# FFN stage: adding the down-projection products into the residual, divided between the Vector engine and a Scalar-copy plus GpSimd-add path

A Trainium2 kernel in raw Bass, reviewed for correctness before it was run.

## The reference

~~~python
import jax, jax.numpy as jnp
from jax import lax
import numpy as np
D_MODEL = 1024
BATCH = 1
SEQ = 1024
DEPTH = 1
DEC_BATCH = 8
DEC_SEQ = 4
PAST_LEN = 4096
PAGE_SIZE = 128
N_HEADS = 8
HEAD_DIM = 64
N_KV_HEADS = 2
N_IDX_HEADS = 4
IDX_DIM = 64
CONV_DIM = 512
CONV_WIDTH = 3
D_FF = 2816
N_META = 16
TOPK_MAX = 256
TOPK_FRACTION = 4
Q_BLOCK = 128
ROPE_THETA = 500000.0
ROPE_FRACTION = 4
NORM_EPS = 1e-6
kernel_name = "dsa_shortconv_gated_hybrid_step"
def _split_points():
    sizes = [N_HEADS * HEAD_DIM, N_KV_HEADS * HEAD_DIM, N_KV_HEADS * HEAD_DIM,
             N_IDX_HEADS * IDX_DIM, IDX_DIM, N_IDX_HEADS,
             CONV_DIM, CONV_DIM, CONV_DIM, D_MODEL, D_MODEL]
    pts, acc = [], 0
    for s in sizes[:-1]:
        acc += s
        pts.append(acc)
    return pts
def _proj_width():
    return (N_HEADS * HEAD_DIM + 2 * N_KV_HEADS * HEAD_DIM + N_IDX_HEADS * IDX_DIM + IDX_DIM
            + N_IDX_HEADS + 3 * CONV_DIM + 2 * D_MODEL)
def rms_norm(x, g):
    x32 = x.astype(jnp.float32)
    r = lax.rsqrt(jnp.mean(x32 * x32, axis=-1, keepdims=True) + NORM_EPS)
    return (x32 * r).astype(x.dtype) * g
def partial_rope(x, pos):
    rot = x.shape[-1] // ROPE_FRACTION
    half = rot // 2
    inv = jnp.power(ROPE_THETA, -jnp.arange(half, dtype=jnp.float32) * 2.0 / rot)
    ang = pos.astype(jnp.float32)[:, None] * inv[None, :]
    cos = jnp.cos(ang)[:, None, :].astype(x.dtype)
    sin = jnp.sin(ang)[:, None, :].astype(x.dtype)
    x1, x2, xp = x[..., :half], x[..., half:rot], x[..., rot:]
    return jnp.concatenate([x1 * cos - x2 * sin, x2 * cos + x1 * sin, xp], axis=-1)
def causal_dwconv(u, prev, w):
    T = u.shape[1]
    full = jnp.concatenate([prev.astype(u.dtype), u], axis=1)
    out = full[:, 0:T] * w[0]
    for j in range(1, CONV_WIDTH):
        out = out + full[:, j:j + T] * w[j]
    return out, full[:, T:]
def indexer_scores(qi, wi, ki):
    s = jax.nn.relu(jnp.einsum('bqhd,bsd->bqhs', qi, ki))
    return jnp.einsum('bqhs,bqh->bqs', s, wi).astype(jnp.float32)
def sparse_attend(q, k_sel, v_sel, valid):
    Bn, Q = q.shape[0], q.shape[1]
    qg = q.reshape(Bn, Q, N_KV_HEADS, N_HEADS // N_KV_HEADS, HEAD_DIM)
    logits = jnp.einsum('bqngd,bqsnd->bqngs', qg, k_sel).astype(jnp.float32) * (HEAD_DIM ** -0.5)
    logits = jnp.where(valid[:, :, None, None, :], logits, -jnp.inf)
    p = jax.nn.softmax(logits, axis=-1).astype(v_sel.dtype)
    o = jnp.einsum('bqngs,bqsnd->bqngd', p, v_sel)
    return o.reshape(Bn, Q, N_HEADS * HEAD_DIM)
def make_prompt_attend(T, k_top):
    def attend(q, k, v, qi, ki, wi):
        Bn = q.shape[0]
        n_blk = -(-T // Q_BLOCK)
        pad = n_blk * Q_BLOCK - T
        def blocks(a):
            a = jnp.pad(a, [(0, 0), (0, pad)] + [(0, 0)] * (a.ndim - 2))
            return jnp.moveaxis(a.reshape((Bn, n_blk, Q_BLOCK) + a.shape[2:]), 1, 0)
        qpos = jnp.arange(n_blk * Q_BLOCK).reshape(n_blk, Q_BLOCK)
        kpos = jnp.arange(T)
        bidx = jnp.arange(Bn)[:, None, None]
        def one_block(xs):
            qb, qib, wib, qp = xs
            scores = indexer_scores(qib, wib, ki)
            scores = jnp.where(kpos[None, None, :] <= qp[None, :, None], scores, -jnp.inf)
            vals, idx = lax.top_k(scores, k_top)
            return sparse_attend(qb, k[bidx, idx], v[bidx, idx], jnp.isfinite(vals))
        out = lax.map(one_block, (blocks(q), blocks(qi), blocks(wi), qpos))
        return jnp.moveaxis(out, 0, 1).reshape(Bn, n_blk * Q_BLOCK, -1)[:, :T]
    return attend
def make_sample_attend(cache_k_l, cache_v_l, cache_kidx_l, page_table, k_top):
    def attend(q, k, v, qi, ki, wi):
        Bn, DS = q.shape[0], q.shape[1]
        L = PAST_LEN + DS
        ki_past = cache_kidx_l[page_table].reshape(Bn, PAST_LEN, IDX_DIM).astype(ki.dtype)
        ki_all = jnp.concatenate([ki_past, ki], axis=1)
        scores = indexer_scores(qi, wi, ki_all)
        qpos = PAST_LEN + jnp.arange(DS)
        kpos = jnp.arange(L)
        scores = jnp.where(kpos[None, None, :] <= qpos[None, :, None], scores, -jnp.inf)
        vals, idx = lax.top_k(scores, k_top)
        bidx = jnp.arange(Bn)[:, None, None]
        past_i = jnp.minimum(idx, PAST_LEN - 1)
        phys = page_table[bidx, past_i // PAGE_SIZE]
        off = past_i % PAGE_SIZE
        new_i = jnp.clip(idx - PAST_LEN, 0, DS - 1)
        is_new = (idx >= PAST_LEN)[..., None, None]
        k_sel = jnp.where(is_new, k[bidx, new_i], cache_k_l[phys, off].astype(k.dtype))
        v_sel = jnp.where(is_new, v[bidx, new_i], cache_v_l[phys, off].astype(v.dtype))
        return sparse_attend(q, k_sel, v_sel, jnp.isfinite(vals))
    return attend
def trunk_layer(x, pos, attend, conv_prev, ffn_prev, w_in, w_pa, w_pb, w_o, conv_w,
                norm1, norm2, ffn_up, ffn_conv_w, ffn_down):
    Bn, T, _ = x.shape
    hn = rms_norm(x, norm1)
    proj = hn @ w_in
    q, k, v, qi, ki, wi, cb, cc, cx, ga, gb = jnp.split(proj, _split_points(), axis=-1)
    q = partial_rope(q.reshape(Bn, T, N_HEADS, HEAD_DIM), pos)
    k = partial_rope(k.reshape(Bn, T, N_KV_HEADS, HEAD_DIM), pos)
    v = v.reshape(Bn, T, N_KV_HEADS, HEAD_DIM)
    qi = partial_rope(qi.reshape(Bn, T, N_IDX_HEADS, IDX_DIM), pos)
    ki = partial_rope(ki[:, :, None, :], pos)[:, :, 0, :]
    wi = wi * ((N_IDX_HEADS * IDX_DIM) ** -0.5)
    a = attend(q, k, v, qi, ki, wi)
    u, conv_new = causal_dwconv(cc * cx, conv_prev, conv_w)
    b = cb * u
    mixed = jax.nn.sigmoid(ga) * (a @ w_pa) + jax.nn.sigmoid(gb) * (b @ w_pb)
    x = x + mixed @ w_o
    hn2 = rms_norm(x, norm2)
    ua, ub = jnp.split(hn2 @ ffn_up, 2, axis=-1)
    ua_c, ffn_new = causal_dwconv(ua, ffn_prev, ffn_conv_w)
    x = x + (jax.nn.silu(ua_c) * ub) @ ffn_down
    return x, k, v, ki, conv_new, ffn_new
def setup_inputs(seed: int = 0) -> dict:
    key = jax.random.key(seed)
    ks = jax.random.split(key, 24)
    n_pages = PAST_LEN // PAGE_SIZE
    n_used = DEC_BATCH * n_pages
    n_pool = n_used + n_used // 4
    f32 = jnp.float32
    nrm = lambda k, shp, s: jax.random.normal(k, shp, f32) * s
    page_table = jax.random.permutation(ks[0], n_pool)[:n_used].reshape(DEC_BATCH, n_pages).astype(jnp.int32)
    return {
        "x_prompt": nrm(ks[1], (BATCH, SEQ, D_MODEL), 1.0),
        "x_sample": nrm(ks[2], (DEC_BATCH, DEC_SEQ, D_MODEL), 1.0),
        "cache_k": nrm(ks[3], (DEPTH, n_pool, PAGE_SIZE, N_KV_HEADS, HEAD_DIM), 1.0),
        "cache_v": nrm(ks[4], (DEPTH, n_pool, PAGE_SIZE, N_KV_HEADS, HEAD_DIM), 1.0),
        "cache_kidx": nrm(ks[5], (DEPTH, n_pool, PAGE_SIZE, IDX_DIM), 1.0),
        "state_conv": nrm(ks[6], (DEPTH, DEC_BATCH, CONV_WIDTH - 1, CONV_DIM), 1.0),
        "state_ffn_conv": nrm(ks[7], (DEPTH, DEC_BATCH, CONV_WIDTH - 1, D_FF), 1.0),
        "page_table": page_table,
        "meta_tokens": nrm(ks[8], (N_META, D_MODEL), 1.0),
        "w_in": nrm(ks[9], (DEPTH, D_MODEL, _proj_width()), D_MODEL ** -0.5),
        "w_pa": nrm(ks[10], (DEPTH, N_HEADS * HEAD_DIM, D_MODEL), (N_HEADS * HEAD_DIM) ** -0.5),
        "w_pb": nrm(ks[11], (DEPTH, CONV_DIM, D_MODEL), CONV_DIM ** -0.5),
        "w_o": nrm(ks[12], (DEPTH, D_MODEL, D_MODEL), D_MODEL ** -0.5),
        "conv_w": nrm(ks[13], (DEPTH, CONV_WIDTH, CONV_DIM), CONV_WIDTH ** -0.5),
        "norm1": 1.0 + nrm(ks[14], (DEPTH, D_MODEL), 0.01),
        "norm2": 1.0 + nrm(ks[15], (DEPTH, D_MODEL), 0.01),
        "ffn_up": nrm(ks[16], (DEPTH, D_MODEL, 2 * D_FF), D_MODEL ** -0.5),
        "ffn_conv_w": nrm(ks[17], (DEPTH, CONV_WIDTH, D_FF), CONV_WIDTH ** -0.5),
        "ffn_down": nrm(ks[18], (DEPTH, D_FF, D_MODEL), D_FF ** -0.5),
        "norm_final": 1.0 + nrm(ks[19], (D_MODEL,), 0.01),
    }
def reference(x_prompt, x_sample, cache_k, cache_v, cache_kidx, state_conv, state_ffn_conv, page_table,
              meta_tokens, w_in, w_pa, w_pb, w_o, conv_w, norm1, norm2, ffn_up, ffn_conv_w, ffn_down,
              norm_final):
    Bp = x_prompt.shape[0]
    T_p = SEQ + N_META
    k_top_p = min(TOPK_MAX, T_p // TOPK_FRACTION)
    k_top_s = min(TOPK_MAX, (PAST_LEN + DEC_SEQ) // TOPK_FRACTION)
    pos_p = jnp.arange(T_p)
    pos_s = PAST_LEN + jnp.arange(DEC_SEQ)
    meta = jnp.broadcast_to(meta_tokens[None].astype(x_prompt.dtype), (Bp, N_META, D_MODEL))
    h_p = jnp.concatenate([meta, x_prompt], axis=1)
    h_s = x_sample
    prompt_attend = make_prompt_attend(T_p, k_top_p)
    kp, vp, kip, cp, fp = [], [], [], [], []
    ksm, vsm, kism, csm, fsm = [], [], [], [], []
    for l in range(DEPTH):
        weights = (w_in[l], w_pa[l], w_pb[l], w_o[l], conv_w[l], norm1[l], norm2[l],
                   ffn_up[l], ffn_conv_w[l], ffn_down[l])
        zc = jnp.zeros((Bp, CONV_WIDTH - 1, CONV_DIM), h_p.dtype)
        zf = jnp.zeros((Bp, CONV_WIDTH - 1, D_FF), h_p.dtype)
        h_p, k1, v1, ki1, c1, f1 = trunk_layer(h_p, pos_p, prompt_attend, zc, zf, *weights)
        sample_attend = make_sample_attend(cache_k[l], cache_v[l], cache_kidx[l], page_table, k_top_s)
        h_s, k2, v2, ki2, c2, f2 = trunk_layer(h_s, pos_s, sample_attend, state_conv[l],
                                               state_ffn_conv[l], *weights)
        kp.append(k1); vp.append(v1); kip.append(ki1); cp.append(c1); fp.append(f1)
        ksm.append(k2); vsm.append(v2); kism.append(ki2); csm.append(c2); fsm.append(f2)
    y_prompt = rms_norm(h_p, norm_final)[:, N_META:]
    y_sample = rms_norm(h_s, norm_final)
    return (y_prompt, y_sample,
            jnp.stack(kp), jnp.stack(vp), jnp.stack(kip), jnp.stack(cp), jnp.stack(fp),
            jnp.stack(ksm), jnp.stack(vsm), jnp.stack(kism), jnp.stack(csm), jnp.stack(fsm))
_drawn_inputs = setup_inputs
def setup_inputs(seed=0):
    import zlib
    import numpy as np
    out = dict(_drawn_inputs(seed))
    spreads = {}
    factors = {'norm1': 4.08,
     'norm2': 32.346,
     'norm_final': 32.218,
     'cache_k': 4.153,
     'cache_v': 4.668,
     'cache_kidx': 4.337}
    for name, (base, spread) in spreads.items():
        noise = np.random.default_rng([zlib.crc32(name.encode()), seed]).standard_normal(out[name].shape)
        drawn = base * np.exp(spread * noise) if base else spread * noise
        out[name] = __import__('jax').numpy.asarray(drawn.astype(out[name].dtype))
    for name, factor in factors.items():
        out[name] = (out[name] * factor).astype(out[name].dtype)
    return out
~~~

## The kernel before

This version passed the check below.

Parts that the change does not touch are left out, as marked.

~~~python
import numpy as np
import concourse.bass as bass
from concourse import mybir
from contextlib import ExitStack
F32 = mybir.dt.float32
F32R = mybir.dt.float32r
BF16 = mybir.dt.bfloat16
U8 = mybir.dt.uint8
I32 = mybir.dt.int32
U32 = mybir.dt.uint32
ACT = mybir.ActivationFunctionType
ALU = mybir.AluOpType
AX = mybir.AxisListType
D = 1024
SEQ = 1024
META = 16
TP = SEQ + META
NB, DS = 8, 4
NS = NB * DS
PAST, PAGE = 4096, 128
NPAGES = PAST // PAGE
NPOOL = NB * NPAGES * 5 // 4
TOK = TP + NS
CH = 358
TW = 3 * CH
KB = D // 128
H, HD, NKV, G = 8, 64, 2, 4
NIH = 4
CD = 512
CB = CD // 128
FF = 2816
FB = FF // 128
EPS = 1e-6
TOPK = 256
SM = HD ** -0.5
NEG = -3.0e38
BIG = 1.0e30
QC, KC, VC, QIC, KIC, WIC = 0, 512, 640, 768, 1024, 1088
CBC, CCC, CXC, GAC, GBC = 1092, 1604, 2116, 2628, 3652
PW = 4676
NT = 9
ROWS = [128] * 8 + [TOK - 1024]
QROWS = [128] * 8 + [TP - 1024]
NK = [min(128 * (i + 1), TP) for i in range(NT)]
QB0 = TOPK // 128
SOFF = {}
# ... lines 47 to 50 left out
SW = _o
MOFF = []
# ... lines 53 to 56 left out
MW = _o
SQ = PAST // 4
SSW = SQ + NS
NSEL = NT - QB0 + 1
RUN = 8
GATHER = 128 * RUN
NGA = PAST // GATHER
PPG = GATHER // PAGE
GRP = 512
NGRP = PAST // GRP
BASE = 16640
CONSTS = {}
CONST_W = 0
# ... lines 70 to 73 left out
SBUF_END = 229368
class Map:
    R0 = BASE
    R1 = R0 + KB * TW * 4
    W = R1 + 2 * KB * TW * 4
    C = W + 9 * 4096
    R2 = C + 33 * 512
    END = SBUF_END
    TOTAL = END // 32 * 32 - 4320
# ... lines 83 to 93 left out
class Sems:
    def __init__(self, nc, ctx, stage):
        self.nc, self.ctx, self.stage = nc, ctx, stage
    def __call__(self, name):
        return self.nc.alloc_semaphore(f"{self.stage}_{name}")
# ... lines 99 to 117 left out
class Core:
    def __init__(self, nc, ins, outs):
        self.nc, self.i, self.o = nc, ins, outs
        self.ps = nc.alloc_psum_tensor("ps", [128, 8, 512], F32)
# ... lines 122 to 149 left out
        self.xsave = nc.dram_tensor("x_save", [128, KB * TW], F32)
        self.mixb = nc.dram_tensor("mix_b", [KB, 128, TW], F32)
        self.siga = nc.dram_tensor("sig_a", [KB, 128, TW], F32)
    def acc(self, s):
        return self.ps[:, 3 * s:3 * s + 3, 0:CH]
    def onerow(self, rows, n):
        return self.c["ones"][0:rows, 0:1].broadcast_to([rows, n])
    def flat(self, bank, n, rows=128):
        return self.ps[:].rearrange("p b c -> p (b c)")[0:rows, 512 * bank:512 * bank + n]
def tri(ap):
    return ap.rearrange("p (c n) -> p c n", c=3)
def split_product(pe, core, out_set, kblocks, wh, wl, bh, bl, rows=128, before=None):
# ... lines 162 to 213 left out
def x_rows(ins, t):
# ... lines 215 to 220 left out
    return [((0, own), xp[SEQ - own:SEQ]), ((own, own + NS), ins["x_sample"].rearrange("b s d -> (b s) d"))]
def load_stage(nc, core, ahead):
    r2 = At(nc, Map.R2, Map.END)
    rows = [r2(f"x_rows{s}", [128, D]) for s in range(3)]
# ... lines 225 to 231 left out
    with ExitStack() as ctx:
# ... lines 233 to 242 left out
        with nc.Block() as block:
# ... lines 244 to 310 left out
            def _(dve):
# ... lines 312 to 323 left out
                dve.wait_ge(own, 1)
                dve.tensor_reduce(page[:], picked[:].rearrange("p (m q) -> p m q", q=PPG), AX.X, ALU.add).then_inc(own, 1)
                dve.wait_ge(own, 2)
                dve.tensor_scalar(core.rows[:], page[:], float(PAGE // RUN), core.c["lane"], ALU.mult, ALU.add)
# ... lines 328 to 348 left out
def take_sums(dve, core, summed, taken):
# ... lines 350 to 352 left out
    dve.wait_ge(taken, 1)
def norm_stage(nc, core, which, name, ahead, total=None):
    r2 = At(nc, Map.R2, Map.TOTAL)
    y = [r2(f"{name}_y{k}", [128, TOK]) for k in range(KB)]
# ... lines 357 to 365 left out
    with nc.Block() as block:
        @block.tensor
        def _(pe):
# ... lines 369 to 376 left out
            ahead.w.product(pe, 0, 0, 0, m=ahead.m,
                            before=lambda k: pe.wait_ge(lo_odd if k % 2 else lo_even, k // 2 + 1)).then_inc(ahead.ready, 1)
        @block.scalar
        def _(act):
# ... lines 381 to 455 left out
EVERY = slice(0, 128)
WIDE = HD + NIH
# ... lines 458 to 468 left out
PA = KB // 2
# ... lines 470 to 532 left out
def index_stage(nc, core, hd, w, acc_ready, following):
# ... lines 534 to 544 left out
    with ExitStack() as ctx:
# ... lines 546 to 553 left out
        with nc.Block() as block:
# ... lines 555 to 629 left out
            def _(act):
                act.wait_ge(acc_ready, 1)
                act.activation(tri(raw[0][0:HD, :]), core.acc(0)[0:HD], ACT.Copy)
                act.activation(tri(wi_rows[HD:WIDE, :]), core.acc(0)[HD:WIDE], ACT.Copy).then_inc(raw_copied, 1)
                for u in (1, 2):
                    act.wait_ge(acc_ready, u + 1)
                    act.activation(tri(raw[u][:]), core.acc(u % 2), ACT.Copy).then_inc(raw_copied, 1)
                act.wait_ge(acc_ready, 4)
                scale = float((NIH * HD) ** -0.5)
# ... lines 639 to 657 left out
            def _(dve):
                for u in range(3):
# ... lines 660 to 663 left out
                    dve.wait_ge(acc_free_d, u + 1)
                    dve.tensor_tensor(rot[u], rot[u], tmp[0][:], ALU.add).then_inc(roped, 1)
                    dve.wait_ge(roped, u + 1)
                for u in range(3):
# ... lines 668 to 703 left out
            def _(pool):
# ... lines 705 to 708 left out
                for i, qb in enumerate(blocks):
# ... lines 710 to 712 left out
                    pool.affine_select(out=s, in_=s, compare_op=ALU.is_ge, fill=NEG, base=0,
                                       pattern=[[-1, k - 128 * qb]], channel_multiplier=1).then_inc(masked, 1)
def sample_index_stage(nc, core, hd, ahead):
    r = At(nc, hd.behind_scores, Map.END)
    ring = 8
# ... lines 718 to 820 left out
class Search:
    LINKS = 5 + NSEL - 1
# ... lines 823 to 894 left out
SEARCH_A = [1, 3, 5, 7, 9, 11]
def gate_stage(nc, core, hd, w):
# ... lines 897 to 907 left out
    with ExitStack() as ctx:
# ... lines 909 to 919 left out
        A = 3 * CB
        B = A + 3 * KB
# ... lines 922 to 961 left out
        with nc.Block() as block:
# ... lines 963 to 1050 left out
            def _(act):
                for n in range(A):
                    c, k = divmod(n, 3)
                    if k == 0:
                        act.wait_ge(ready, n + 1)
                        after(act, cx_ok, c)
                        act.activation(tri(cc), core.acc(n % 2), ACT.Copy).then_inc(free_a, 1)
                    if k == 2:
                        act.wait_ge(b_ok, c + 1)
# ... lines 1060 to 1062 left out
                with act.Fori(0, pairs) as i:
                    for part in range(6):
                        n, k, jj = A + 6 * i + part, part % 3, part // 3
                        if k == 0:
                            act.wait_ge(ready, n + 1)
                            act.wait_ge(free_d, 2 * CB + 2 * i + jj)
                            act.activation(tri(sg), core.acc(part % 2), ACT.Sigmoid).then_inc(free_a, 1)
                        if k == 2:
                            act.wait_ge(ready, n + 1)
                            act.wait_ge(sig_stored[jj], 16 * i + 1)
                            act.activation(tri(sa[jj]), core.acc(part % 2), ACT.Sigmoid).then_inc(free_a, 1)
                        w.hi(act, n + 3, k, 16 * (CB + 2 * i + jj + 2), ready)
                        row = act.snap(2 * i + jj)
# ... lines 1076 to 1083 left out
                for m in range(third):
                    n = B + m
                    act.wait_ge(ready, n + 1)
                    act.mul(tri(hd.raw[m][:]), core.acc(n % 2), 1.0 if m < 2 else SM).then_inc(free_a, 1)
                    if m + 3 < third:
                        w.hi(act, n + 3, n % 3, 16 * (B // 3 + 2), ready)
# ... lines 1090 to 1126 left out
            def _(dve):
# ... lines 1128 to 1131 left out
                for n in range(A):
                    c, k = divmod(n, 3)
                    if k == 1:
# ... lines 1135 to 1137 left out
                        if c >= 1:
                            find.sync()
                        dve.tensor_tensor(tri(p[:, 2:2 + TW]), tri(cc), core.acc(n % 2), ALU.mult).then_inc(free_d, 1)
                        dve.wait_ge(free_d, 2 * c + 1)
                        dve.tensor_copy(hd.p6[:, :, 0:2], core.conv[:, c, 0:16].rearrange("p (b w) -> p b w", w=2))
# ... lines 1143 to 1153 left out
                        for x in (1, 2):
                            find.sync()
                            dve.scalar_tensor_tensor(u[:, 0:TP], p[:, x:x + TP], tap[x], u[:, 0:TP], ALU.mult, ALU.add)
                            find.link(dve.scalar_tensor_tensor(us, hd.p6[:, :, x:x + 4], tap[x], us, ALU.mult, ALU.add))
                    if k == 2:
                        dve.wait_ge(ready, n + 1)
                        find.sync()
                        after(dve, b_lo, c)
                        dve.tensor_tensor(tri(bf), tri(u), core.acc(n % 2), ALU.mult).then_inc(free_d, 1)
                        dve.wait_ge(free_d, 2 * c + 2)
                        dve.tensor_copy(hd.p6[:, 0, 0:1], hd.p6[:, 0, 0:1]).then_inc(b_ok, 1)
                    if n in SEARCH_A:
                        steps += 1
                        find.step(steps)
                at0 = find.at
                with dve.Fori(0, pairs) as i:
                    find.at = at0 + 6 * Search.LINKS * i
                    for part in range(6):
                        n, k, jj = A + 6 * i + part, part % 3, part // 3
                        if k == 1:
                            dve.wait_ge(ready, n + 1)
                            dve.wait_ge(free_a, CB + 4 * i + 2 * jj + 1)
                            dve.wait_ge(mix_stored[jj], 16 * i + 1)
                            dve.tensor_tensor(tri(mb[jj]), tri(sg), core.acc(part % 2), ALU.mult).then_inc(free_d, 1)
                        find.step(8 + 6 * i + part)
                find.at = at0 + 6 * Search.LINKS * pairs
                find.settle(8 + 24)
                masks(dve, find)
def rope_stage(nc, core, hd):
    r1 = At(nc, Map.R1, Map.R1 + 22528)
    tmp = [r1(f"sined{u}", [128, TW]) for u in range(2)]
    k_out = r1("k_out", [128, NT, 128])
# ... lines 1186 to 1189 left out
    with ExitStack() as ctx:
# ... lines 1191 to 1218 left out
        with nc.Block() as block:
            @block.tensor
            def _(pe):
                for u in range(count):
                    if u >= 2:
                        pe.wait_ge(sined, u - 1)
                    for c in range(3):
                        last = pe.matmul(core.acc(u % 2)[:, c, :], core.c["perm"], raw[u][:, c * CH:(c + 1) * CH],
                                         start=True, stop=True)
                    last.then_inc(partner, 1)
# ... lines 1229 to 1256 left out
            def _(dve):
                dve.memset(hd.qs[:].rearrange("p b n -> p (b n)"), 0.0).then_inc(zeroed, 1)
                for u in range(count):
                    dve.wait_ge(partner, u + 1)
                    if u >= 2:
                        dve.wait_ge(roped, u - 1)
                    dve.tensor_tensor(tri(tmp[u % 2][:]), tri(core.c["sin"]), core.acc(u % 2), ALU.mult).then_inc(sined, 1)
                    dve.wait_ge(cosined, u + 1)
                    dve.wait_ge(sined, u + 1)
                    dve.tensor_tensor(dst[u], dst[u], tmp[u % 2][:], ALU.add).then_inc(roped, 1)
                    if u >= 3:
                        low(dve, u - 1)
# ... lines 1269 to 1291 left out
def prompt_attention_stage(nc, core, hd):
    result_buffers(nc, core)
    steps = NT * H
    r1 = At(nc, Map.R1, Map.R1 + 22528)
    probs = [r1(f"probs{s}", [128, TP]) for s in range(4)]
    top, sums, inv = (r1(name, [128, steps]) for name in ("minus_max", "sums", "inverse_sums"))
    w = At(nc, Map.W, Map.C)
    ph = w("probs_turned_hi", [128, NT, G, 128], F32R)
    pl = w("probs_turned_lo", [128, NT, G, 128], F32R)
    ident = core.c["ident"]
    with ExitStack() as ctx:
# ... lines 1303 to 1334 left out
        with nc.Block() as block:
            @block.tensor
            def _(pe):
                for i in range(steps + 5):
                    if i < steps:
# ... lines 1340 to 1349 left out
                        last.then_inc(logits, 1)
                    if i >= 4 and (i - 4) % G == G - 1:
                        group = (i - 4) // G
                        qb = group // NKV
# ... lines 1354 to 1356 left out
                        for k in range(qb + 1):
                            rows = min(128, NK[qb] - 128 * k)
                            for x, (a, b) in enumerate(((hd.vh, ph), (hd.vh, pl), (hd.vl, ph))):
                                last = pe.matmul(core.flat(6 + group % 2, G * n).rearrange("p (g n) -> p g n", g=G),
                                                 a[0:rows, k, :], b[0:rows, k, :, 0:n],
                                                 start=(k == 0 and x == 0), stop=(k == qb and x == 2))
                        last.then_inc(valued, 1)
                    if 0 <= i - 3 < steps:
# ... lines 1365 to 1375 left out
            def _(act):
                for i in range(steps + 5):
# ... lines 1378 to 1384 left out
                    if 0 <= i - 1 < steps:
# ... lines 1386 to 1391 left out
                        act.activation(probs[j % 4][0:n, 0:k], core.flat(bank(j), k, n), ACT.Exp,
                                       bias=top[0:n, j:j + 1], accum_out=sums[0:n, j:j + 1]).then_inc(probs_ok, 1)
                    if i >= 4 and (i - 4) % G == G - 1:
                        group = (i - 4) // G
                        act.wait_ge(valued, group + 1)
# ... lines 1397 to 1399 left out
            def _(dve):
                for i in range(steps + 5):
# ... lines 1402 to 1413 left out
                    if 0 <= i - 2 < steps:
# ... lines 1415 to 1421 left out
                        dve.tensor_scalar(row, row, inv[0:n, j:j + 1], None, ALU.mult).then_inc(normed, 1)
                    if i >= 4 and (i - 4) % G == G - 1:
                        group = (i - 4) // G
                        dve.wait_ge(r_hi, group + 1)
                        dst, src = result(core.rl, group)
                        high, _ = result(core.rh, group)
                        dve.tensor_tensor(dst, src, high.bitcast(F32), ALU.subtract).then_inc(r_lo, 1)
def sample_attention_stage(nc, core, hd, ahead):
    r1 = At(nc, Map.R1, Map.W)
    ring = 8
    got = [r1(f"gathered_kv{s}", [128, RUN * 128]) for s in range(ring)]
# ... lines 1433 to 1435 left out
    pt_new = r1("new_probs_turned", [NS, 128])
    r2 = At(nc, hd.end, Map.END)
    kt = r2("keys_turned", [128, 4, GRP])
    pt = [r2(f"sample_probs_turned{s}", [128, 4, 128]) for s in range(2)]
# ... lines 1440 to 1450 left out
    with ExitStack() as ctx:
# ... lines 1452 to 1469 left out
        with nc.Block() as block:
            @block.sync
            def _(sp):
                sp.wait_ge(logits, rounds + 1)
                ahead.fetch(sp)
            @block.gpsimd
            def _(pool):
# ... lines 1477 to 1492 left out
                for n in range(3):
                    ahead.lo(pool, n)
                for slot in range(ring):
                    pool.wait_ge(gathered[slot], 16 * NGRP)
                pool.wait_ge(padded, 1)
            @block.tensor
            def _(pe):
# ... lines 1500 to 1533 left out
                for n in range(2 * items + 1):
# ... lines 1535 to 1549 left out
                    if n >= 1:
# ... lines 1551 to 1554 left out
                        if grp < NGRP:
                            r = rounds + sg * NGRP + grp
                            for b4 in range(4):
                                slot = 4 * (r // 2 % 2) + b4
                                pe.wait_ge(gathered[slot], 16 * (r // 4 + 1))
                                for s in range(4):
                                    last = pe.matmul(out[:, 32 * b4:32 * b4 + 32], got[slot][:, half(r, s)],
                                                     pt[j % 2][:, s, 32 * b4:32 * b4 + 32],
                                                     start=(grp == 0 and b4 == 0 and s == 0), stop=False,
                                                     skip_group_check=True)
                        else:
# ... lines 1566 to 1568 left out
            def _(act):
# ... lines 1570 to 1589 left out
                for n in range(2 * items):
                    if n >= items:
                        ahead.hi(act, n - items)
                    sg, grp = divmod(n, items)
                    act.wait_ge(p_turned, n + 1)
# ... lines 1595 to 1639 left out
def total_up(dve, k, total, square, squared, totalled):
# ... lines 1641 to 1643 left out
    else:
        dve.wait_ge(totalled, k)
        dve.tensor_tensor(total[:], total[:], square[:], ALU.add).then_inc(totalled, 1)
def mix_stage(nc, core, w, ahead):
    r2 = At(nc, Map.R2, Map.END)
    sa = [r2(f"sig_a_in{s}", [128, TW]) for s in range(2)]
    mb = [r2(f"mix_b_in{s}", [128, TW]) for s in range(2)]
    part = [r2(f"gated{s}", [128, TW]) for s in range(2)]
    mixed = [r2(f"mixed{s}", [128, TW]) for s in range(2)]
    total = core.total = nc.alloc_sbuf_tensor_at("squares_total", [128, TW], F32, offset=Map.TOTAL)
    loads = PA + KB
    with ExitStack() as ctx:
        sem = Sems(nc, ctx, "mx")
        gates_in = [sem(f"gates_in{s}") for s in range(2)]
        ready, gated, mixed_ok, hi, lo = sem("acc_ready"), sem("gated"), sem("mixed_ok"), sem("hi"), sem("lo")
        added, x_in, squared, totalled = sem("added"), sem("x_in"), sem("squared"), sem("totalled")
        wo = core.i["w_o"][0]
        arrived = [0] * loads
        for n in range(loads):
            arrived[n] = (arrived[n - 3] if n >= 3 else 0) + (32 if n < PA else 16)
        def mix(pool, t):
            pool.wait_ge(gated, t + 1)
            after(pool, lo, t - 1)
            pool.tensor_tensor(mixed[t % 2][:], part[t % 2][:], mb[t % 2][:], ALU.add).then_inc(mixed_ok, 1)
            if t % 2:
                n = t // 2 + 3
                w.lo(pool, n, n % 3)
        with nc.Block() as block:
            @block.sync
            def _(sp):
# ... lines 1674 to 1683 left out
                sp.wait_ge(w.lo_done, loads - 1)
                ahead.fetch(sp)
            @block.tensor
            def _(pe):
                for t in range(2 * KB):
# ... lines 1689 to 1696 left out
                    else:
                        n = PA + t - KB
                        pe.wait_ge(gated, min(t - 1, KB))
                        after(pe, added, t - KB - 1)
                        w.product(pe, n, n % 3, t % 2,
                                  before=(lambda k: pe.wait_ge(lo, k + 1)) if t == KB else None).then_inc(ready, 1)
            @block.scalar
            def _(act):
# ... lines 1705 to 1717 left out
                for j in range(KB):
                    n = PA + 3 + j
                    if n < loads:
                        w.hi(act, n, n % 3, arrived[n], ready)
                    act.wait_ge(added, j + 1)
                    act.wait_ge(lo, KB)
                    after(act, totalled, j - 1)
# ... lines 1725 to 1728 left out
                    mix(pool, t)
                pool.wait_ge(ready, KB)
                pool.dma_start(core.x[:].rearrange("p k t -> p (k t)"), core.xsave.ap()).then_inc(x_in, 16)
                mix(pool, KB - 1)
                for n in range(PA + 3, loads):
                    w.lo(pool, n, n % 3)
                pool.wait_ge(x_in, 16)
            @block.vector
            def _(dve):
                for t in range(KB + 1):
                    if t < KB:
                        dve.wait_ge(ready, t + 1)
                        dve.wait_ge(gates_in[t % 2], 32 * (t // 2 + 1))
                        after(dve, mixed_ok, t - 1)
                        dve.tensor_tensor(tri(part[t % 2][:]), tri(sa[t % 2][:]), core.acc(t % 2), ALU.mult).then_inc(gated, 1)
                    if t >= 1:
                        dve.wait_ge(hi, t)
                        dve.tensor_tensor(core.al[:, t - 1, :], mixed[(t - 1) % 2][:], core.ah[:, t - 1, :].bitcast(F32),
                                          ALU.subtract).then_inc(lo, 1)
                dve.wait_ge(x_in, 16)
                for j in range(KB):
                    dve.wait_ge(ready, KB + j + 1)
                    x = tri(core.x[:, j, :])
                    dve.tensor_tensor(x, x, core.acc(j % 2), ALU.add).then_inc(added, 1)
                    if j >= 1:
                        total_up(dve, j - 1, total, mixed[(j - 1) % 2], squared, totalled)
                total_up(dve, KB - 1, total, mixed[(KB - 1) % 2], squared, totalled)
def ffn_stage(nc, core, w, up):
    r2 = At(nc, Map.R2, Map.TOTAL)
    p = r2("ffn_a", [128, TW + 2])
    ub = r2("ffn_b", [128, TW])
    u = r2("ffn_conv", [128, TW])
    s = r2("ffn_silu", [128, TW])
    h = r2("ffn_inner", [128, TW])
    hh = r2("ffn_inner_hi", [128, TW], F32R)
    hl = r2("ffn_inner_lo", [128, TW], F32R)
    taps = r2("ffn_taps", [128, 19])
    p6 = r2("ffn_samples", [128, NB, 6])
    states = r2("ffn_states", [128, FB, 18])
    out = r2("ffn_states_out", [18, FF])
    EARLY = KB
    with ExitStack() as ctx:
        sem = Sems(nc, ctx, "ff")
        down, added = sem("down"), sem("added")
        ua_copied, ub_copied, taps_ok = sem("ua_copied"), sem("ub_copied"), sem("taps_ok")
        p6_ok, states_ok, conv, silued = sem("p6_ok"), sem("states_ok"), sem("conv"), sem("silued")
        h_ok, h_hi, h_lo, padded = sem("h_ok"), sem("h_hi"), sem("h_lo"), sem("padded")
        turned, copied, stored = sem("states_turned"), sem("states_copied"), sem("states_stored")
        squared, totalled = sem("squared"), sem("totalled")
        wup, wdown = core.i["ffn_up"][0], core.i["ffn_down"][0]
        def split_hi(act, slot, turn, *used):
            act.wait_ge(w.arrived[slot], 16 * (turn + 1))
            if used:
                act.wait_ge(*used)
            act.activation(core.wh[slot][:], core.wr[slot][:], ACT.Copy).then_inc(w.hi_done, 1)
        with nc.Block() as block:
            @block.sync
            def _(sp):
                def up_fetch(slot, at, done):
                    after(sp, w.lo_done, done)
                    sp.dma_start(core.wr[slot][:].rearrange("p (k m) -> p k m", m=128), by_rows(wup, bass.ds(at, 128)))\
                        .then_inc(w.arrived[slot], 16)
                def down_fetch(at, done):
                    after(sp, w.lo_done, done)
                    sp.dma_start(core.wr[2][:], wdown[bass.ds(at, 128), :]).then_inc(w.arrived[2], 16)
                with sp.Fori(1, FB) as j:
                    up_fetch(0, 128 * j, 3 * j - 2)
                    up_fetch(1, 128 * j + FF, 3 * j - 1)
                    down_fetch(128 * j - 128, 3 * j - 1)
                down_fetch(FF - 128, 3 * FB - 1)
                sp.wait_ge(copied, 1)
                sp.dma_start(core.o["ffn_conv_prompt"][0, 0], out[0:2, :]).then_inc(stored, 16)
                sp.dma_start(core.o["ffn_conv_sample"][0].rearrange("b w c -> (b w) c"), out[2:18, :]).then_inc(stored, 16)
                sp.wait_ge(stored, 32)
            @block.tensor
            def _(pe):
                def project(j):
                    first = isinstance(j, int)
                    for slot in range(1 if first else 0, 2):
                        pe.wait_ge(w.lo_done, slot + 1 if first else 3 * j + slot)
                        if not first:
                            pe.wait_ge(added, EARLY + 8 * j - 9 + slot)
                            pe.wait_ge((ua_copied, ub_copied)[slot], j)
                        split_product(pe, core, slot, KB,
                                      lambda k: core.wh[slot][:, 128 * k:128 * k + 128],
                                      lambda k: core.wl[slot][:, 128 * k:128 * k + 128],
                                      lambda k: core.ah[:, k, :], lambda k: core.al[:, k, :]).then_inc(up, 1)
                def collect(j, ahead):
                    pe.wait_ge(w.lo_done, 3 * j + 5 if ahead else 3 * j + 3)
                    pe.wait_ge(h_lo, j + 1)
                    for d in range(KB):
                        if d >= 2:
                            pe.wait_ge(added, EARLY + 8 * j + d - 1)
                        elif ahead:
                            pe.wait_ge((ua_copied, ub_copied)[d], j + 2)
                        else:
                            pe.wait_ge(added, EARLY + 8 * j - 1 + d)
                        split_product(pe, core, d % 2, 1,
                                      lambda k: core.wh[2][:, 128 * d:128 * d + 128],
                                      lambda k: core.wl[2][:, 128 * d:128 * d + 128],
                                      lambda k: hh[:], lambda k: hl[:]).then_inc(down, 1)
                project(0)
                with pe.Fori(1, FB) as j:
                    project(j)
                    collect(j - 1, True)
                collect(FB - 1, False)
                pe.wait_ge(added, EARLY + 8 * FB)
                pe.wait_ge(states_ok, FB)
                for k in range(FB):
                    last = pe.transpose(core.flat(0, FF, 18)[:, 128 * k:128 * k + 128], states[:, k, :], core.c["ident"])
                last.then_inc(turned, 1)
            @block.scalar
            def _(act):
                def turn(j, last=False):
                    first = isinstance(j, int) and j == 0
                    act.wait_ge(up, 2 * j + 1)
                    if not first:
                        act.wait_ge(conv, 4 * j)
                        act.wait_ge(states_ok, j)
                    act.activation(tri(p[:, 2:2 + TW]), core.acc(0), ACT.Copy).then_inc(ua_copied, 1)
                    if not last:
                        split_hi(act, 0, j + 1, up, 2 * j + 1)
                    act.wait_ge(up, 2 * j + 2)
                    if not first:
                        act.wait_ge(h_ok, j)
                    act.activation(tri(ub[:]), core.acc(1), ACT.Copy).then_inc(ub_copied, 1)
                    if not last:
                        split_hi(act, 1, j + 1, up, 2 * j + 2)
                    act.wait_ge(conv, 4 * j + 4)
                    if first:
                        act.wait_ge(padded, 1)
                    else:
                        act.wait_ge(h_ok, j)
                    act.activation(s[:], u[:], ACT.Silu).then_inc(silued, 1)
                    if first:
                        split_hi(act, 2, j)
                    else:
                        split_hi(act, 2, j, down, 8 * j)
                    act.wait_ge(h_ok, j + 1)
                    if not first:
                        act.wait_ge(down, 8 * j)
                        act.wait_ge(h_lo, j)
                    act.activation(hh[:], h[:], ACT.Copy).then_inc(h_hi, 1)
                turn(0)
                with act.Fori(1, FB - 1) as j:
                    turn(j)
                turn(FB - 1, last=True)
                for k in range(KB):
                    act.wait_ge(added, EARLY + 8 * (FB - 1) + k + 1)
                    after(act, totalled, k - 1)
                    act.activation((s, ub)[k % 2][:], core.x[:, k, :], ACT.Square).then_inc(squared, 1)
                act.wait_ge(turned, 1)
                act.activation(out[:], core.flat(0, FF, 18), ACT.Copy).then_inc(copied, 1)
            @block.gpsimd
            def _(pool):
                def split_lo(slot, done):
                    pool.wait_ge(w.hi_done, done)
                    pool.tensor_tensor(core.wl[slot][:], core.wr[slot][:], core.wh[slot][:].bitcast(F32), ALU.subtract)\
                        .then_inc(w.lo_done, 1)
                def turn(j, last=False):
                    first = isinstance(j, int) and j == 0
                    if not last:
                        split_lo(0, 3 * j + 3)
                        split_lo(1, 3 * j + 4)
                    pool.wait_ge(silued, j + 1)
                    pool.wait_ge(ub_copied, j + 1)
                    if not first:
                        pool.wait_ge(h_hi, j)
                        pool.wait_ge(h_lo, j)
                    pool.tensor_tensor(h[:], s[:], ub[:], ALU.mult).then_inc(h_ok, 1)
                    split_lo(2, 3 * j + (3 if last else 5))
                    pool.wait_ge(h_hi, j + 1)
                    pool.tensor_tensor(hl[:], h[:], hh[:].bitcast(F32), ALU.subtract).then_inc(h_lo, 1)
                pool.memset(p[:, 0:2], 0.0)
                pool.memset(u[:, TOK:TW], 0.0).then_inc(padded, 1)
                pool.wait_ge(padded, 1)
                turn(0)
                with pool.Fori(1, FB - 1) as j:
                    turn(j)
                turn(FB - 1, last=True)
            @block.vector
            def _(dve):
                def convolve(j):
                    us = u[:, TP:TOK].rearrange("p (b t) -> p b t", t=DS)
                    new = p[:, 2 + TP:2 + TOK].rearrange("p (b t) -> p b t", t=DS)
                    first = isinstance(j, int) and j == 0
                    dve.wait_ge(ua_copied, j + 1)
                    dve.wait_ge(taps_ok, j + 1)
                    dve.tensor_copy(p6[:, :, 0:2], taps[:, 0:16].rearrange("p (b w) -> p b w", w=2))
                    dve.tensor_copy(p6[:, :, 2:6], new).then_inc(p6_ok, 1)
                    row = states[:, bass.ds(j, 1), :]
                    dve.tensor_copy(row[:, :, 0:2], p[:, TP:TP + 2].rearrange("p (a w) -> p a w", a=1))
                    dve.tensor_copy(row[:, :, 2:18].rearrange("p a (b w) -> p (a b) w", w=2), new[:, :, 2:4])\
                        .then_inc(states_ok, 1)
                    dve.wait_ge(p6_ok, j + 1)
                    if not first:
                        dve.wait_ge(silued, j)
                    else:
                        dve.wait_ge(padded, 1)
                    dve.tensor_scalar(u[:, 0:TP], p[:, 0:TP], taps[:, 16:17], None, ALU.mult)
                    dve.tensor_scalar(us, p6[:, :, 0:4], taps[:, 16:17], None, ALU.mult).then_inc(conv, 1)
                    for x in (1, 2):
                        dve.wait_ge(conv, 4 * j + x)
                        dve.scalar_tensor_tensor(u[:, 0:TP], p[:, x:x + TP], taps[:, 16 + x:17 + x], u[:, 0:TP],
                                                 ALU.mult, ALU.add)
                        dve.scalar_tensor_tensor(us, p6[:, :, x:x + 4], taps[:, 16 + x:17 + x], us, ALU.mult, ALU.add)\
                            .then_inc(conv, 1 if x == 1 else 2)
                    dve.wait_ge(conv, 4 * j + 4)
                def fetch_taps(j):
                    dve.tensor_copy(taps[:], core.fconv[:, bass.ds(j, 1), :].rearrange("p a r -> p (a r)"))\
                        .then_inc(taps_ok, 1)
                def add(j, last=False):
                    for d in range(KB):
                        dve.wait_ge(down, 8 * j + d + 1)
                        dve.wait_ge(added, EARLY + 8 * j + d - 7)
                        x = tri(core.x[:, d, :])
                        dve.tensor_tensor(x, x, core.acc(d % 2), ALU.add).then_inc(added, 1)
                        if last and d >= 1:
                            total_up(dve, d - 1, core.total, (s, ub)[(d - 1) % 2], squared, totalled)
                    if last:
                        total_up(dve, KB - 1, core.total, (s, ub)[(KB - 1) % 2], squared, totalled)
                dve.memset(p6[:, 0, 0:2], 0.0).then_inc(added, EARLY)
                dve.wait_ge(added, EARLY)
                fetch_taps(0)
                convolve(0)
                fetch_taps(1)
                with dve.Fori(1, FB - 1) as j:
                    convolve(j)
                    add(j - 1)
                    fetch_taps(j + 1)
                convolve(FB - 1)
                add(FB - 2)
                add(FB - 1, last=True)
def output_stage(nc, core):
    r2 = At(nc, Map.R2, Map.TOTAL)
    rows = [r2(f"y_rows{s}", [128, D]) for s in range(3)]
    gain = r2("gain_of_every_token", [128, D])
    parts = [2 if t == NT - 1 else 1 for t in range(NT)]
    sem = Sems(nc, None, "out")
    summed, taken, rooted, own, gain_in = sem("summed"), sem("taken"), sem("rooted"), sem("own"), sem("gain_in")
    turned, copied = sem("turned"), sem("copied")
    stored = [sem(f"stored{s}") for s in range(3)]
    with nc.Block() as block:
        @block.tensor
        def _(pe):
            sum_features(pe, core, core.total, summed)
            for t in range(NT):
                after(pe, copied, t - 2)
                n = ROWS[t]
                for k in range(KB):
                    last = pe.transpose(core.flat(2 * (t % 3), D, n)[:, 128 * k:128 * k + 128],
                                        core.x[:, k, 128 * t:128 * t + n], core.c["ident"])
                last.then_inc(turned, 1)
        @block.scalar
        def _(act):
            act.dma_start(gain[:], core.i["norm_final"].rearrange("(a d) -> a d", a=1).broadcast_to([128, D]))\
                .then_inc(gain_in, 16)
            inverse_roots(act, None, core, rooted, own)
            act.wait_ge(gain_in, 16)
        @block.vector
        def _(dve):
            take_sums(dve, core, summed, taken)
# ... lines 1991 to 2011 left out
OUTS = {
# ... lines 2013 to 2018 left out
def program(nc, ins, outs):
    core = Core(nc, ins, outs)
    core.hd = Heads(nc)
    hd = core.hd
    def first():
        ix = index_ahead(nc, core)
        gt = gate_ahead(nc, core)
# ... lines 2026 to 2028 left out
    def second():
        mx = mix_ahead(nc, core)
        ff = ffn_ahead(nc, core)
        return [lambda: rope_stage(nc, core, hd), lambda: prompt_attention_stage(nc, core, hd),
                lambda: sample_attention_stage(nc, core, hd, mx), lambda: mix_stage(nc, core, mx.w, ff),
                lambda: norm_stage(nc, core, 1, "norm2", ff, core.total),
                lambda: ffn_stage(nc, core, ff.w, ff.ready), lambda: output_stage(nc, core)]
    for group in (first, second):
        with nc.cleanup_on_exit():
            for stage in group():
                stage()
    return core
def kernel(x_prompt, x_sample, cache_k, cache_v, cache_kidx, state_conv, state_ffn_conv, page_table,
# ... lines 2042 to 2051 left out
    ins = {name: nc.dram_tensor(f"in_{name}", list(a.shape), I32 if name == "page_table" else F32,
                                kind="ExternalInput").ap() for name, a in arrays.items()}
    outs = {name: nc.dram_tensor(f"out_{name}", list(shape), F32, kind="ExternalOutput").ap()
# ... lines 2055 to 2059 left out
~~~

## The change

The Vector engine used to add all eight down-projection blocks of every trip from PSUM into `core.x`. The change leaves it the even blocks. The Scalar engine copies the odd blocks out of `core.acc(1)` into two `carried` buffers, and GpSimd adds those into `core.x`. The final trip stays wholly on the Vector engine so that the squares for the last norm follow as before, and the new buffers share space with `out`, which is written only at the end.

~~~diff
--- before.py
+++ after.py
@@ -1764,13 +1764,17 @@
     hl = r2("ffn_inner_lo", [128, TW], F32R)
     taps = r2("ffn_taps", [128, 19])
     p6 = r2("ffn_samples", [128, NB, 6])
     states = r2("ffn_states", [128, FB, 18])
+    at_out = At(nc, r2.at, Map.TOTAL)
     out = r2("ffn_states_out", [18, FF])
-    EARLY = KB
+    carried = [at_out(f"ffn_down_carried{x}", [128, TW]) for x in range(2)]
+    ODD = KB // 2
+    LAST = ODD * FB
     with ExitStack() as ctx:
         sem = Sems(nc, ctx, "ff")
         down, added = sem("down"), sem("added")
+        carried_ok, added_odd = sem("carried"), sem("added_odd")
         ua_copied, ub_copied, taps_ok = sem("ua_copied"), sem("ub_copied"), sem("taps_ok")
         p6_ok, states_ok, conv, silued = sem("p6_ok"), sem("states_ok"), sem("conv"), sem("silued")
         h_ok, h_hi, h_lo, padded = sem("h_ok"), sem("h_hi"), sem("h_lo"), sem("padded")
         turned, copied, stored = sem("states_turned"), sem("states_copied"), sem("states_stored")
@@ -1806,9 +1810,9 @@
                     first = isinstance(j, int)
                     for slot in range(1 if first else 0, 2):
                         pe.wait_ge(w.lo_done, slot + 1 if first else 3 * j + slot)
                         if not first:
-                            pe.wait_ge(added, EARLY + 8 * j - 9 + slot)
+                            pe.wait_ge((added, carried_ok)[slot], ODD * j)
                             pe.wait_ge((ua_copied, ub_copied)[slot], j)
                         split_product(pe, core, slot, KB,
                                       lambda k: core.wh[slot][:, 128 * k:128 * k + 128],
                                       lambda k: core.wl[slot][:, 128 * k:128 * k + 128],
@@ -1816,14 +1820,16 @@
                 def collect(j, ahead):
                     pe.wait_ge(w.lo_done, 3 * j + 5 if ahead else 3 * j + 3)
                     pe.wait_ge(h_lo, j + 1)
                     for d in range(KB):
-                        if d >= 2:
-                            pe.wait_ge(added, EARLY + 8 * j + d - 1)
+                        if d >= 2 and ahead:
+                            pe.wait_ge((added, carried_ok)[d % 2], ODD * (j + 1) + d // 2)
+                        elif d >= 2:
+                            pe.wait_ge(added, LAST + d - 1)
                         elif ahead:
                             pe.wait_ge((ua_copied, ub_copied)[d], j + 2)
                         else:
-                            pe.wait_ge(added, EARLY + 8 * j - 1 + d)
+                            pe.wait_ge((added, carried_ok)[d], ODD * (j + 1))
                         split_product(pe, core, d % 2, 1,
                                       lambda k: core.wh[2][:, 128 * d:128 * d + 128],
                                       lambda k: core.wl[2][:, 128 * d:128 * d + 128],
                                       lambda k: hh[:], lambda k: hl[:]).then_inc(down, 1)
@@ -1831,15 +1837,20 @@
                 with pe.Fori(1, FB) as j:
                     project(j)
                     collect(j - 1, True)
                 collect(FB - 1, False)
-                pe.wait_ge(added, EARLY + 8 * FB)
+                pe.wait_ge(added, LAST + KB)
                 pe.wait_ge(states_ok, FB)
                 for k in range(FB):
                     last = pe.transpose(core.flat(0, FF, 18)[:, 128 * k:128 * k + 128], states[:, k, :], core.c["ident"])
                 last.then_inc(turned, 1)
             @block.scalar
             def _(act):
+                def carry(j):
+                    for d in range(1, KB, 2):
+                        act.wait_ge(down, 8 * j + d + 1)
+                        act.wait_ge(added_odd, ODD * (j + 1) + d // 2 - 1)
+                        act.activation(tri(carried[d // 2 % 2][:]), core.acc(1), ACT.Copy).then_inc(carried_ok, 1)
                 def turn(j, last=False):
                     first = isinstance(j, int) and j == 0
                     act.wait_ge(up, 2 * j + 1)
                     if not first:
@@ -1859,8 +1870,10 @@
                         act.wait_ge(padded, 1)
                     else:
                         act.wait_ge(h_ok, j)
                     act.activation(s[:], u[:], ACT.Silu).then_inc(silued, 1)
+                    if not first:
+                        carry(j - 1)
                     if first:
                         split_hi(act, 2, j)
                     else:
                         split_hi(act, 2, j, down, 8 * j)
@@ -1873,9 +1886,9 @@
                 with act.Fori(1, FB - 1) as j:
                     turn(j)
                 turn(FB - 1, last=True)
                 for k in range(KB):
-                    act.wait_ge(added, EARLY + 8 * (FB - 1) + k + 1)
+                    act.wait_ge(added, LAST + k + 1)
                     after(act, totalled, k - 1)
                     act.activation((s, ub)[k % 2][:], core.x[:, k, :], ACT.Square).then_inc(squared, 1)
                 act.wait_ge(turned, 1)
                 act.activation(out[:], core.flat(0, FF, 18), ACT.Copy).then_inc(copied, 1)
@@ -1895,11 +1908,19 @@
                     if not first:
                         pool.wait_ge(h_hi, j)
                         pool.wait_ge(h_lo, j)
                     pool.tensor_tensor(h[:], s[:], ub[:], ALU.mult).then_inc(h_ok, 1)
+                    if not first:
+                        add_odd(j - 1)
                     split_lo(2, 3 * j + (3 if last else 5))
                     pool.wait_ge(h_hi, j + 1)
                     pool.tensor_tensor(hl[:], h[:], hh[:].bitcast(F32), ALU.subtract).then_inc(h_lo, 1)
+                def add_odd(j):
+                    for d in range(1, KB, 2):
+                        pool.wait_ge(carried_ok, ODD * (j + 1) + d // 2 + 1)
+                        pool.wait_ge(added_odd, ODD * j + d // 2 + 1)
+                        pool.tensor_tensor(core.x[:, d, :], core.x[:, d, :], carried[d // 2 % 2][:], ALU.add)\
+                            .then_inc(added_odd, 1)
                 pool.memset(p[:, 0:2], 0.0)
                 pool.memset(u[:, TOK:TW], 0.0).then_inc(padded, 1)
                 pool.wait_ge(padded, 1)
                 turn(0)
@@ -1938,18 +1959,25 @@
                     dve.tensor_copy(taps[:], core.fconv[:, bass.ds(j, 1), :].rearrange("p a r -> p (a r)"))\
                         .then_inc(taps_ok, 1)
                 def add(j, last=False):
                     for d in range(KB):
+                        if d % 2 and not last:
+                            continue
                         dve.wait_ge(down, 8 * j + d + 1)
-                        dve.wait_ge(added, EARLY + 8 * j + d - 7)
+                        if last:
+                            dve.wait_ge((added, added_odd)[d % 2], LAST - ODD + d // 2 + 1)
+                        else:
+                            dve.wait_ge(added, ODD * j + d // 2 + 1)
                         x = tri(core.x[:, d, :])
                         dve.tensor_tensor(x, x, core.acc(d % 2), ALU.add).then_inc(added, 1)
                         if last and d >= 1:
                             total_up(dve, d - 1, core.total, (s, ub)[(d - 1) % 2], squared, totalled)
                     if last:
                         total_up(dve, KB - 1, core.total, (s, ub)[(KB - 1) % 2], squared, totalled)
-                dve.memset(p6[:, 0, 0:2], 0.0).then_inc(added, EARLY)
-                dve.wait_ge(added, EARLY)
+                dve.memset(p6[:, 0, 0:2], 0.0).then_inc(added, ODD)
+                dve.memset(p6[:, 1, 0:2], 0.0).then_inc(carried_ok, ODD)
+                dve.memset(p6[:, 2, 0:2], 0.0).then_inc(added_odd, ODD)
+                dve.wait_ge(added, ODD)
                 fetch_taps(0)
                 convolve(0)
                 fetch_taps(1)
                 with dve.Fori(1, FB - 1) as j:
~~~

## The check

The check is the build for the chip, then a run in the instruction-level simulator with its race detector on. The run must end, and the outputs must be finite and agree with the reference within bounds. The ways it can end:

A. it passes
B. a data race: two accesses to the same memory (SBUF, PSUM or DRAM) that nothing orders, a PSUM bank conflict among them
C. a semaphore race: a wait that different increments can meet, or an increment or clear that is not ordered with a wait and can change what the wait sees
D. deadlock or hang: instructions wait on each other for ever, whether the build finds the cycle, the simulator stops, or the run times out
E. NaN or inf turns up in an output or on the way
F. wrong values: finite, but they differ from the reference by more than the check allows
G. a read of memory that was never written or still holds another tile's data, or an access out of bounds
H. the build refuses the kernel: no space, an operand or instruction that the hardware rules do not allow, or a check of the builder such as low-precision accumulation
I. the chip stops the program with an error

## The review, before the run

Constants: KB = 8, FB = 22, ODD = 4, LAST = 88. `added`, `carried_ok` and `added_odd` each start at 4 through a Vector memset. Event (j, d) of each is complete at 4 + 4j + d//2 + 1.

**Least trusted place: reuse of the two `carried` buffers.**
- Index `d // 2 % 2` sends d = 1, 5 to buffer 0 and d = 3, 7 to buffer 1.
- The copy for (j, 5) must follow GpSimd's add of (j, 1), complete at 4j+5. The wait `ODD * (j + 1) + d // 2 - 1` gives 4j+5.
- The copy for (j, 1) must follow the add of (j-1, 5), complete at 4j+3. The wait gives 4j+3.
- At j = 0 the waits for d = 1, 3 are 3 and 4, which the memset meets.
- GpSimd reads after `carried_ok` reaches 4(j+1) + d//2 + 1, exactly that copy.

**PSUM banks.** Banks 0–2 are `acc(0)` and banks 3–5 are `acc(1)`. The Trainium skill's PSUM page forbids two engines in one bank and quadrant at once, so each handover matters.
- `project(j)` slot 0 needs the add of (j-2, 6), and slot 1 the copy of (j-2, 7). Both complete at 4j, and the wait is `ODD * j`.
- `collect(j, True)` at d = 0, 1 waits for `ua_copied` or `ub_copied` at j+2, unchanged. At d ≥ 2 it needs (j, d-2), complete at 4(j+1) + d//2, as waited.
- `collect(21, False)` at d = 0, 1 needs (20, 6) and (20, 7), both at 88, which is `ODD * (j + 1)`. At d ≥ 2 it waits for 88 + d - 1, the Vector add of (21, d-2).
- The transposes over banks 0–5 wait for `LAST + KB` = 96. That is 4 + 84 + 8 increments.

**`core.x`.** Even rows belong to Vector until the end. Its wait `ODD * j + d // 2 + 1` is its own add of the preceding trip. GpSimd's odd-row wait has the same form on `added_odd`. In the last trip Vector takes odd rows after `added_odd` reaches 84 + d//2 + 1, which is GpSimd's add of (20, d). `carry` and `add_odd` run for 0..20, the last call coming from `turn(21, last=True)`.

**Deadlock.** In turn j, Scalar copies `ua` and `ub` and signals `silued` before `carry(j - 1)`. GpSimd therefore finishes `h` and reaches `add_odd(j - 1)`, releasing buffers for d = 5, 7. Vector finishes `convolve(j)` before `add(j - 1)`, so Silu does not wait on an add. `split_hi(act, 2, ...)` and `split_lo(2, ...)` follow in the same order on both engines, so `hi_done` and `lo_done` counts are unchanged. Of `h_lo` and `lo_done`, PE needs only the preceding turn's. No cycle appears.

**Semaphore origin.** `carried_ok` is raised by Vector, then Scalar. Scalar first waits for `conv` and `added_odd`, both after the memsets. `added_odd` is raised by Vector, then GpSimd, which first waits for it to be nonzero. Increments from different engines are ordered.

**`p6` memsets.** Vector waits only on `added`, but `convolve(0)` also waits for `taps_ok`, raised by a later Vector instruction. The existing code relies on the same in-order completion.

**Aliasing.** `carried` starts where `out` starts: two buffers of about 4.3 KB inside 11264 bytes. Scalar writes `out` after `turned`, which follows `added` = 96. That follows the add of (21, 7), which waited for `added_odd` = 88, GpSimd's last read. The definitions of `At` and the location of `core.fconv` are not shown. `r2.at` and a dead region under `out` are the remaining assumptions, and the region sizes make both likely.

**Shapes and numerics.** `carried` is [128, TW] F32, fully written from three 358-column pieces. GpSimd touches only SBUF. The copy and add are fp32 and each row keeps its accumulation order. Two more semaphores are a small addition.

A 90%, B 3%, C 2%, D 2%, E 0.5%, F 1%, G 0.5%, H 1%, I 0%.

Forecast: A.

## The result

The version passed the check. It also gave the right result on a Trainium2 chip.

## Why

The outcome is a pass in the simulator with its race detector on, and a right result on a chip. No run with a part left out is shown, so the slips below are worked from the code and marked "not run".

**The carried buffers.** The Scalar engine fills `carried[d // 2 % 2]` and GpSimd reads it. Buffer 0 serves d = 1 and 5, buffer 1 serves d = 3 and 7. With ODD = 4, the add of (j, d) leaves `added_odd` at 4j + d // 2 + 5. The line `act.wait_ge(added_odd, ODD * (j + 1) + d // 2 - 1)` gives 4j+3, 4j+4, 4j+5 and 4j+6 for d = 1, 3, 5, 7. Those are the adds of (j-1, 5), (j-1, 7), (j, 1) and (j, 3), the last readers of each buffer. One less would let the copies of d = 5 and 7 overwrite a buffer that GpSimd may still be reading, a race (not run). At d = 1 and 3 the wait on `down` already follows `h_lo`, which GpSimd raises after `add_odd(j - 1)`. Two more would make each copy wait for the add of its own block, a deadlock (not run).

**The order inside a turn.** The ring has two buffers and a trip has four odd blocks, so Scalar cannot finish `carry(j - 1)` unless GpSimd is adding.
- In Scalar's code the Silu that raises `silued` comes before `carry(j - 1)`, and `split_hi(act, 2, j, down, 8 * j)` comes after it.
- In GpSimd's code the wait on `silued` comes before `add_odd(j - 1)`, and `split_lo(2, ...)` comes after it.
- With `carry` ahead of the Silu, Scalar would stop at d = 5 for an add, while GpSimd waited for `silued` (not run).
- With `add_odd` after `split_lo(2, ...)`, GpSimd would wait for `hi_done` from a `split_hi` that Scalar reaches only after `carry` (not run).

**The two accumulators.** Before the last trip, the down products in the even set are now released by Vector through `added`, those in the odd set by Scalar through `carried_ok`. In `project(j)` the line `pe.wait_ge((added, carried_ok)[slot], ODD * j)` asks for 4j on each, the values left by blocks (j-2, 6) and (j-2, 7), or at j = 1 by the starting memsets. In `collect` on the looping trips, d ≥ 2 asks for 4(j+1) + d // 2 on the matching semaphore, which block (j, d-2) leaves. Waiting on `added` for both slots would not cover Scalar's read of `acc(1)`, and TensorE could write those banks during it (not run).

**The last trip.** After trips 0 to 20, all three counters stand at 4 + 84 = 88 = LAST. `collect(FB - 1, False)` waits for 88 on `added` at d = 0 and on `carried_ok` at d = 1. It then waits for `LAST + d - 1`, because Vector now counts all eight blocks on `added`.

**Rows of `core.x`.** An odd row passes from GpSimd to Vector through `(added, added_odd)[d % 2]` at 84 + d // 2 + 1, the value left by the add of (20, d). With `added` alone, nothing in that line would order Vector's read of the odd row after GpSimd's write (not run). The wait on `down` before it reaches back to `h_lo`, which GpSimd raises after `add_odd(20)` in its code, so this wait may be a second cover.

**The space under `out`.** `at_out` is opened at `r2.at` just before `out` is placed, so it should start at the same offset as `out`; the definition of `At` is not shown. Two buffers of 4296 bytes fit under 11264. Scalar writes `out` after `turned`. TensorE raises `turned` after `added` reaches 96, and the eighth of those last adds waited for `added_odd` at 88, GpSimd's final add.

**Not settled.** The passes do not show which waits are needed and which are spare, nor whether the division of work is faster.

## On a chip

This version did run right on a chip. A simulator pass alone would leave open the real timing of the engines, in particular Vector and GpSimd instructions with two SBUF inputs holding each other up at the shared read port. The Trainium skill's SBUF page describes that contention as blocking, so it bears on speed; the order of accesses between engines rests on the semaphores in the code.

## The review in hindsight

The forecast was right. The deciding step was giving every block one completion count, "Event (j, d) of each is complete at 4 + 4j + d//2 + 1", and then setting each wait against it: the reuse of `carried`, the release of both accumulators and the handover of odd rows in the last trip.

The deadlock paragraph was also needed. It saw that `silued` is raised before `carry(j - 1)`, so that GpSimd "reaches `add_odd(j - 1)`, releasing buffers for d = 5, 7". A count of increments alone would not have shown that, because the totals stay the same when the calls are moved.

It named as assumptions the value of `r2.at` and that nothing live lies under `out`. Both passing runs are consistent with them.

## What to carry to other kernels

When one consumer of a shared counter is split into several, give each block a completion count on its new semaphore and recheck every wait, including the first trip, where a starting increment stands in, and the last trip, where the numbering changes. When a two-buffer ring serves more than two blocks per trip, check also where each engine's code places the producing and consuming calls among its other waits, because equal totals do not exclude a cycle. When a PSUM accumulator gets a new reader, check that the next TensorE write is ordered after that read has completed, by the reader's own semaphore or by a chain of waits that includes it; the Trainium skill's PSUM page says the hardware does not hold two engines apart in one bank and quadrant.
